# A change to a kernel

A Trainium2 kernel in Tile for eight cores. Each change is traced through the code before it is run; then its result is given, and at the end why.

## The inputs

From the reference program:

~~~python
D_MODEL = 1024
BATCH = 1
SEQ = 256
DEPTH = 2
N_A_LAYERS = DEPTH // 2
N_B_LAYERS = DEPTH - N_A_LAYERS
EPS = 1e-6
D_RNN = D_MODEL
RG_HEADS = 4
RG_BLOCK = D_RNN // RG_HEADS
CONV_W = 4
RG_C = 8.0
HEAD_DIM = 128
N_HEADS = D_MODEL // HEAD_DIM
D_ATT = N_HEADS * HEAD_DIM
MOBA_BLOCK = 256
MOBA_TOPK = 3
Q_CHUNK = 16
NEG_INF = -1e30
kernel_name = 'hawk_moba_yoco_hybrid'
_drawn_inputs = setup_float32
def setup_float32(seed: int = 0) -> dict:
    key = jax.random.key(0)
    ks = jax.random.split(key, 24)
    f32 = jnp.float32
    def nrm(k, shape, scale):
        return scale * jax.random.normal(k, shape, f32)
    a0 = jax.random.uniform(ks[12], (N_A_LAYERS, D_RNN), f32, 0.9, 0.999)
    s0 = a0 ** (1.0 / RG_C)
    return {
        'x': nrm(ks[0], (BATCH, SEQ, D_MODEL), 1.0),
        'c': nrm(ks[1], (BATCH, D_MODEL), 1.0),
        'mod_w': nrm(ks[2], (DEPTH, D_MODEL, 3 * D_MODEL), 0.5 * D_MODEL ** -0.5),
        'mod_b': nrm(ks[3], (DEPTH, 3 * D_MODEL), 0.02),
        'norm_g': 1.0 + nrm(ks[4], (DEPTH, D_MODEL), 0.02),
        'rg_w_in': nrm(ks[5], (N_A_LAYERS, D_MODEL, 2 * D_RNN), D_MODEL ** -0.5),
        'rg_conv_w': nrm(ks[6], (N_A_LAYERS, CONV_W, D_RNN), CONV_W ** -0.5),
        'rg_conv_b': nrm(ks[7], (N_A_LAYERS, D_RNN), 0.01),
        'rg_w_a': nrm(ks[8], (N_A_LAYERS, RG_HEADS, RG_BLOCK, RG_BLOCK), RG_BLOCK ** -0.5),
        'rg_b_a': nrm(ks[9], (N_A_LAYERS, D_RNN), 0.01),
        'rg_w_x': nrm(ks[10], (N_A_LAYERS, RG_HEADS, RG_BLOCK, RG_BLOCK), RG_BLOCK ** -0.5),
        'rg_b_x': nrm(ks[11], (N_A_LAYERS, D_RNN), 0.01),
        'rg_lambda': jnp.log(s0) - jnp.log1p(-s0),
        'rg_w_out': nrm(ks[13], (N_A_LAYERS, D_RNN, D_MODEL), D_RNN ** -0.5),
        'kv_norm_g': 1.0 + nrm(ks[14], (D_MODEL,), 0.02),
        'kv_mod_w': nrm(ks[15], (D_MODEL, 2 * D_MODEL), 0.5 * D_MODEL ** -0.5),
        'kv_mod_b': nrm(ks[16], (2 * D_MODEL,), 0.02),
        'w_kv': nrm(ks[17], (D_MODEL, 2 * D_ATT), D_MODEL ** -0.5),
        'att_w_in': nrm(ks[18], (N_B_LAYERS, D_MODEL, 2 * D_ATT), D_MODEL ** -0.5),
        'att_w_out': nrm(ks[19], (N_B_LAYERS, D_ATT, D_MODEL), D_ATT ** -0.5),
        'final_norm_g': 1.0 + nrm(ks[20], (D_MODEL,), 0.02),
    }
def setup_float32(seed=0):
    import zlib
    import numpy as np
    out = dict(_drawn_inputs(seed))
    spreads = {}
    factors = {'norm_g': 8.0,
     'rg_conv_b': 7.406,
     'rg_b_a': 8.0,
     'rg_b_x': 8.0,
     'kv_norm_g': 8.0,
     'kv_mod_b': 8.0,
     'final_norm_g': 2.957}
    for name, (base, spread) in spreads.items():
        noise = np.random.default_rng([zlib.crc32(name.encode()), seed]).standard_normal(out[name].shape)
        drawn = base * np.exp(spread * noise) if base else spread * noise
        out[name] = jnp.asarray(drawn.astype(out[name].dtype))
    for name, factor in factors.items():
        out[name] = (out[name] * factor).astype(out[name].dtype)
    return out
def setup_inputs():
    return {k: jnp.asarray(v).astype(jnp.bfloat16) for k, v in setup_float32(0).items()}
~~~

## The kernel

This version passes the check below.

~~~python
import concourse.bass as bass
from concourse import mybir
from concourse.libnrt import PhysicalAddress, get_dma_mask_from_physical, logical_to_physical_core_id
AF = mybir.ActivationFunctionType
ALU = mybir.AluOpType
AX = mybir.AxisListType
BF = mybir.dt.bfloat16
F32 = mybir.dt.float32
F16 = mybir.dt.float16
ALL = ("core_a", "core_b", "hbm")
G8 = [list(range(8))]
EPS = 1e-6
YS = 1.0 / 16
SC = 128.0 ** -0.5
def input_shard_spec():
    return {
        "c": (None, ALL),
        "mod_w": (None, ALL, None),
        "kv_mod_w": (ALL, None),
        "rg_conv_w": (None, None, ("core_a", "core_b")),
        "rg_conv_b": (None, ("core_a", "core_b")),
        "rg_w_a": (None, ("core_a", "core_b"), None, "hbm"),
        "rg_w_x": (None, ("core_a", "core_b"), None, "hbm"),
        "rg_b_a": (None, ALL),
        "rg_b_x": (None, ALL),
        "rg_lambda": (None, ALL),
        "rg_w_out": (None, None, ALL),
    }
def kernel(tc, ins, outs):
    nc = tc.nc
    with tc.tile_pool(name="sb", bufs=1) as sb, tc.tile_pool(
        name="ps", bufs=1, space=bass.MemoryType.PSUM
    ) as ps, tc.manual_schedule():
        _body(tc, nc, sb, ps, ins, outs)
def _body(tc, nc, sb, ps, ins, outs):
    V, S, P, T, Q = nc.vector, nc.scalar, nc.gpsimd, nc.tensor, nc.sync
    def st(name, shape, dt=BF):
        return sb.tile(list(shape), dt, name=name)
    def pt(name, shape, bank, dt=F32):
        return ps.tile(list(shape), dt, name=name, tag=f"b{bank}")
    def after(ins_, dep):
        tc.add_manual_dep(
            ins_.ins, dep.ins.name,
            mybir.DependencyInfo(mybir.DependencyClass.Sync, mybir.DependencyReason.DATA),
            reason="pace the loads",
        )
        return ins_
    cT = st("cT", [128, 1])
    wm0 = st("wm0", [128, 2048])
    xs = st("xs", [128, 2, 1024])
    prm = st("prm", [48, 128])
    prg = st("prg", [16, 128])
    prc = st("prc", [16, 128])
    prk = st("prk", [32, 128])
    wu = st("wu", [128, 8, 256])
    wg = st("wg", [128, 8, 128])
    wa = st("wa", [128, 2, 128])
    wx = st("wx", [128, 2, 128])
    wmr = st("wmr", [128, 6144])
    wo = st("wo", [128, 8, 128])
    wk = st("wk", [128, 4, 8, 128])
    w2 = st("w2", [128, 8, 1024])
    fg = st("fg", [128, 256])
    m0a = st("m0a", [128, 8, 16], F32)
    mra = st("mra", [128, 8, 40], F16)
    mga = st("mga", [128, 8, 8], F32)
    ya = [st(f"ya{h}", [128, 8, 128], F16) for h in range(2)]
    xa = st("xa", [128, 8, 2, 128], F16)
    sa = st("sa", [8, 2, 128])
    xr = st("xr", [128, 8, 32], F16)
    oa = st("oa", [128, 8, 32], F16)
    fa = [st(f"fa{h}", [128, 4, 256]) for h in range(2)]
    with tc.collective(
        replica_groups=G8,
        shared_outs=[t[:] for t in (m0a, mra, mga, ya[0], ya[1], xa, sa, xr, oa, *fa)],
        sems=13,
    ) as cc:
        _rest(**locals())
    outv = outs[0][0].rearrange("(h r s) (j c) -> h j s r c", h=2, s=32, j=4)
    for h in range(2):
        for j in range(4):
            (Q if j % 2 == 0 else S).dma_start(out=outv[h, j], in_=fa[h][32 * j : 32 * j + 32, :, :])
def _rest(tc, nc, sb, ps, ins, outs, V, S, P, T, Q, st, pt, after, cT, wm0, xs, prm, prg, prc, prk, wu, wg, wa, wx,
          wmr, wo, wk, w2, fg, m0a, mra, mga, ya, xa, sa, xr, oa, fa, cc):
    S.dma_start(out=cT[:], in_=ins["c"].rearrange("a p -> p a"))
    Q.dma_start(out=wm0[:], in_=ins["mod_w"][0, :, 0:2048])
    Q.dma_start(out=prm[0:48, :], in_=ins["mod_b"].rearrange("l (m p) -> (l m) p", p=128))
    xv = ins["x"][0].rearrange("(t p) d -> p t d", p=128)
    for t in range(2):
        Q.dma_start(out=xs[:, t, :], in_=xv[:, t, :])
    S.dma_start(out=prg[:], in_=ins["norm_g"].rearrange("l (m p) -> (l m) p", p=128))
    S.preload_act_table_set("natural_log_exp_and_others")
    wz = st("wz", [128, 512])
    V.memset(wz[:], 0.0)
    ones = st("ones", [128, 128])
    V.memset(ones[:], 1.0)
    inv = st("inv", [8, 128])
    V.memset(inv[:], 1.0 / 1024)
    epsc = st("epsc", [128, 1], F32)
    V.memset(epsc[:], EPS)
    us = st("us", [128, 2, 260], F16)
    V.memset(us[:, :, 0:3], 0.0)
    ident = st("ident", [128, 128])
    P.affine_select(
        out=ident[:], in_=ones[:], pattern=[[1, 128]], compare_op=ALU.is_equal,
        fill=0.0, base=0, channel_multiplier=-1,
    )
    rows = {}
    at = 0
    for name, ap in (
        ("conv_w", ins["rg_conv_w"][0].rearrange("j (h p) -> (j h) p", p=128)),
        ("conv_b", ins["rg_conv_b"].rearrange("a (h p) -> (a h) p", p=128)),
        ("lam", ins["rg_lambda"]),
        ("b_a", ins["rg_b_a"]),
        ("b_x", ins["rg_b_x"]),
    ):
        n = ap.shape[0]
        rows[name] = (at, at + n)
        P.dma_start(out=prc[at : at + n, :], in_=ap[:, :])
        at += n
    nprc = at
    mkq = st("mkq", [128, 128])
    P.affine_select(
        out=mkq[:], in_=wz[:, 0:128], pattern=[[-1, 128]], compare_op=ALU.is_ge,
        fill=-1e30, base=0, channel_multiplier=1,
    )
    misc = pt("misc", [128, 512], 4)
    def warm(n, bank, cols=256):
        spare = pt("spare", [128, 256], bank)
        for _ in range(n):
            T.matmul(spare[:, 0:cols], lhsT=wz[:, 0:128], rhs=wz[:, 0:cols], start=True, stop=True)
    pid = Q.partition_id()
    vpid = V.partition_id()
    w_in = ins["rg_w_in"][0].rearrange("(k p) c -> p k c", p=128)
    def load_u(k):
        return Q.dma_start(out=wu[:, k : k + 4, :], in_=w_in[:, k : k + 4, bass.ds((pid // 2) * 256, 256)])
    load_u(0)
    warm(14, 6)
    ce = st("ce", [128, 1], F32)
    V.tensor_scalar(ce[:], cT[:], -80.0, None, ALU.max)
    S.activation(ce[:], ce[:], AF.Exp, scale=-1.0)
    id8 = st("id8", [48, 48])
    V.tensor_scalar(id8[:], ident[0:48, 0:48], 0.125, None, ALU.mult)
    V.tensor_scalar(ce[:], ce[:], 1.0, None, ALU.add)
    V.reciprocal(ce[:], ce[:])
    cs = st("cs", [128, 1], F16)
    V.tensor_tensor(cs[:], ce[:], cT[:], ALU.mult)
    for h in range(2):
        V.memset(fa[h][:], 0.0)
    pr = st("pr", [128, 16], F32)
    ng = st("ng", [128, 16], F32)
    def par(name, a=0, b=None):
        lo, hi = rows[name]
        return pr[:, lo + a : (hi if b is None else lo + b)]
    if True:
        sems = list(cc.sems)
        def ag(dst, src, pat="R p f -> S p R f", **kw):
            sem = sems.pop(0)
            inc = cc.remote_dma_broadcast_einops(dst, src, remote_sem=sem, repeat=pat, **kw)
            cc.wait_inc(sem, inc, acquire=[dst])
        def a2a(dst, src):
            sem = sems.pop(0)
            inc = cc.remote_dma_broadcast_einops(
                dst[:], src.rearrange("p (S s) -> p S s", S=8), remote_sem=sem, rearrange="R p S s -> S p R s")
            cc.wait_inc(sem, inc, acquire=[dst[:]])
        def gather_rank0(dst, src):
            pair = [sems.pop(0), sems.pop(0)]
            for arm in tc.SwitchCoreId([mybir.EngineType.Pool], n=128):
                r, base = arm.logical % 8, arm.logical - arm.logical % 8
                to = PhysicalAddress.from_phys(logical_to_physical_core_id(base, arm.node_id_4), node_id=arm.node_id_4)
                masks = [
                    get_dma_mask_from_physical(logical_to_physical_core_id(base + i, arm.node_id_4), to.phys)
                    for i in range(8)
                ]
                cc.remote_dma(dst[r // 4][:, r % 4, :], src, remote_sem=pair[r // 4], pid=to.pnc, routing_id=to.rid,
                              dma_engine_mask=masks[r])
                if r == 0:
                    for h in range(2):
                        cc.wait_inc(pair[h], sum(m.bit_count() for m in masks[4 * h : 4 * h + 4]), acquire=[dst[h][:]])
        ngp = pt("ngp", [128, 16], 5)
        T.matmul(ngp[:], lhsT=prg[:], rhs=ident[0:16, 0:16], start=True, stop=True)
        V.tensor_copy(ng[:], ngp[:])
        T.matmul(misc[:, 128:144], lhsT=prm[0:48, :], rhs=id8[:, 0:16], start=True, stop=False)
        for m in range(16):
            mv = T.matmul(misc[:, 128 + m : 129 + m], lhsT=wm0[:, 128 * m : 128 * m + 128], rhs=cs[:], start=False, stop=(m == 15))
        m0s = st("m0s", [128, 16], F32)
        V.tensor_copy(m0s[:, 0:8], misc[:, 128:136])
        V.scalar_tensor_tensor(m0s[:, 8:16], misc[:, 136:144], 0.125, ng[:, 0:8], ALU.add, ALU.mult)
        ag(m0a[:], m0s[:])
        after(load_u(4), mv)
        Q.dma_start(out=wg[:], in_=w_in[:, :, bass.ds(pid * 128 + 1024, 128)])
        Q.dma_start(out=wa[:], in_=ins["rg_w_a"][0, 0].rearrange("(h p) c -> p h c", p=128))
        Q.dma_start(out=wx[:], in_=ins["rg_w_x"][0, 0].rearrange("(h p) c -> p h c", p=128))
        Q.dma_start(out=wmr[:, 0:1024], in_=ins["mod_w"][0, :, 2048:3072])
        Q.dma_start(out=wmr[:, 1024:3072], in_=ins["mod_w"][1, :, 0:2048])
        Q.dma_start(out=prk[0:16, :], in_=ins["kv_mod_b"].rearrange("(m p) -> m p", p=128))
        Q.dma_start(out=prk[16:24, :], in_=ins["kv_norm_g"].rearrange("(m p) -> m p", p=128))
        Q.dma_start(out=wmr[:, 3072:5120], in_=ins["kv_mod_w"][:, :])
        Q.dma_start(out=wo[:], in_=ins["rg_w_out"][0].rearrange("(p k) c -> p k c", k=8))
        w_qg = ins["att_w_in"][0].rearrange("(k p) (t c) -> p k t c", p=128, t=2)
        w_kv = ins["w_kv"].rearrange("(k p) (t c) -> p k t c", p=128, t=2)
        def load_k(i, a=0, b=8):
            src, t = ((w_qg, 0), (w_kv, 0), (w_kv, 1), (w_qg, 1))[i]
            return Q.dma_start(out=wk[:, i, a:b, :], in_=src[:, a:b, t, bass.ds(pid * 128, 128)])
        load_k(0)
        load_k(1)
        Q.dma_start(out=wmr[:, 5120:6144], in_=ins["mod_w"][1, :, 2048:3072])
        ss = st("ss", [128, 3], F32)
        sqj = st("sqj", [128, 2, 1024])
        S.activation(sqj[:, 0, :], xs[:, 0, :], AF.Square, accum_out=ss[:, 0:1])
        V.scalar_tensor_tensor(sqj[:, 1, 0:512], xs[:, 1, 0:512], 1.0, xs[:, 1, 0:512], ALU.mult, ALU.mult, accum_out=ss[:, 1:2])
        S.activation(sqj[:, 1, 512:1024], xs[:, 1, 512:1024], AF.Square, accum_out=ss[:, 2:3])
        xT = []
        for b in range(4):
            xT.append(pt(f"xT{b}", [128, 2, 256], b))
        for t in range(2):
            for k in range(8):
                T.matmul(xT[k // 2][:, k % 2, 128 * t : 128 * t + 128], lhsT=xs[:, t, 128 * k : 128 * k + 128],
                         rhs=ident[:], start=True, stop=True)
        prp = pt("prp", [128, 16], 7)
        T.matmul(prp[:, 0:nprc], lhsT=prc[0:nprc, :], rhs=ident[0:nprc, 0:nprc], start=True, stop=True)
        warm(2, 6)
        m0 = st("m0", [128, 16], F32)
        V.tensor_reduce(m0[:], m0a[:].rearrange("p r m -> p m r"), AX.X, ALU.add)
        mh = st("mh", [128, 8], F16)
        V.tensor_copy(mh[:], m0[:, 0:8])
        rs = st("rs", [128, 2], F32)
        dg = st("dg", [128, 2, 128], F16)
        hT = [st(f"hT{k}", [128, 256], F16) for k in range(8)]
        def scale_h(k, eng):
            src = xT[k // 2][:, k % 2, :]
            if eng is V:
                V.tensor_scalar(hT[k][:], src, m0[:, 8 + k : 9 + k], None, ALU.mult)
            else:
                S.activation(hT[k][:], src, AF.Copy, scale=m0[:, 8 + k : 9 + k])
        y_ = st("spy", [128, 2], F32)
        sp = st("sp", [128, 1], F32)
        dgc = st("dgc", [128, 8, 128])
        cw = st("cw", [128, 2], F32)
        rsb = st("rsb", [128, 256], F32)
        cb = st("cb", [128, 2], F32)
        hb = st("hb", [128, 2], F32)
        scale_h(0, V)
        scale_h(2, S)
        V.tensor_tensor(ss[:, 1:2], ss[:, 1:2], ss[:, 2:3], ALU.add)
        scale_h(1, V)
        scale_h(3, S)
        V.tensor_copy(pr[:, 0:nprc], prp[:, 0:nprc])
        scale_h(6, S)
        S.activation(rs[:], ss[:, 0:2], AF.Ln, scale=1.0 / 1024, bias=epsc[:])
        S.activation(rs[:], rs[:], AF.Exp, scale=-0.5)
        scale_h(4, V)
        V.tensor_scalar(y_[:, 0:1], par("lam"), -1.0, None, ALU.mult)
        scale_h(5, V)
        V.tensor_tensor(sp[:], y_[:, 0:1], par("lam"), ALU.min)
        scale_h(7, S)
        for t in range(2):
            V.tensor_scalar(dg[:, t, :], ident[:], rs[:, t : t + 1], None, ALU.mult)
        S.activation(sp[:], sp[:], AF.Exp)
        S.activation(sp[:], sp[:], AF.Ln, bias=1.0)
        for i in (1, 3, 5, 7):
            V.tensor_scalar(dgc[:, i, :], ident[:], par("conv_w", i, i + 1), None, ALU.mult)
        for i in (0, 2, 4):
            P.tensor_scalar(dgc[:, i, :], ident[:], par("conv_w", i, i + 1), None, ALU.mult)
        V.tensor_reduce(cw[:], pr[:, 0:8].rearrange("p (j h) -> p h j", h=2), AX.X, ALU.add)
        up = [pt("upA", [128, 256], 5), pt("upB", [128, 256], 6)]
        gp = pt("gp", [128, 256], 7)
        rsp = pt("rsp", [128, 256], 0)
        bup = misc[:, 160:162]
        def shift_u(ks):
            for h in range(2):
                for k in ks:
                    T.matmul(bup[:, h : h + 1], lhsT=wu[:, k, 128 * h : 128 * h + 128], rhs=mh[:, k : k + 1],
                             start=(k == 0 and h == 0), stop=(k == 7 and h == 1))
        shift_u(range(4))
        ORD = (0, 2, 1, 3, 6, 4, 7, 5)
        for k in ORD:
            if k == 5:
                for t in range(2):
                    T.matmul(rsp[:, 128 * t : 128 * t + 128], lhsT=ones[:], rhs=dg[:, t, :], start=True, stop=True)
            for h in range(2):
                T.matmul(up[h][:], lhsT=wu[:, k, 128 * h : 128 * h + 128], rhs=hT[k][:], start=(k == 0), stop=(k == 5))
        S.activation(rsb[:], rsp[:], AF.Copy)
        S.preload_act_table_set("exp_and_others")
        shift_u(range(4, 8))
        bgp = pt("bgp", [128, 1], 1)
        for k in range(8):
            T.matmul(bgp[:], lhsT=wg[:, k, :], rhs=mh[:, k : k + 1], start=(k == 0), stop=(k == 7))
        for k in range(4):
            T.matmul(gp[:], lhsT=wg[:, k, :], rhs=hT[k][:], start=(k == 0), stop=False)
        for h in (1, 0):
            V.tensor_tensor(us[:, h, 3:259], up[h][:], rsb[:], ALU.mult)
            V.tensor_scalar(us[:, h, 0:3], bup[:, h : h + 1].to_broadcast([128, 3]), -1.0, None, ALU.mult)
        for h in (1, 0):
            V.scalar_tensor_tensor(cb[:, h : h + 1], cw[:, h : h + 1], bup[:, h : h + 1], par("conv_b", h, h + 1),
                                   ALU.mult, ALU.add)
        uc = st("uc", [128, 2, 256], F16)
        V.tensor_scalar(dgc[:, 6, :], ident[:], par("conv_w", 6, 7), None, ALU.mult)
        cps = []
        for h in (1, 0):
            cp = pt(f"cp{h}", [128, 256], 2 + h)
            for j in range(4):
                T.matmul(cp[:], lhsT=dgc[:, 2 * j + h, :], rhs=us[:, h, j : j + 256], start=(j == 0), stop=(j == 3))
            cps.append(cp)
        S.activation(uc[:, 1, :], cps[0][:], AF.Identity, bias=cb[:, 1:2])
        V.tensor_scalar(uc[:, 0, :], cps[1][:], cb[:, 0:1], None, ALU.add)
        for k in range(4, 8):
            T.matmul(gp[:], lhsT=wg[:, k, :], rhs=hT[k][:], start=False, stop=(k == 7))
        rp = pt("rp", [128, 256], 5)
        ip = pt("ip", [128, 256], 6)
        T.matmul(rp[:], lhsT=wa[:, 1, :], rhs=uc[:, 1, :], start=True, stop=False)
        T.matmul(ip[:], lhsT=wx[:, 1, :], rhs=uc[:, 1, :], start=True, stop=False)
        T.matmul(rp[:], lhsT=wa[:, 0, :], rhs=uc[:, 0, :], start=False, stop=True)
        T.matmul(ip[:], lhsT=wx[:, 0, :], rhs=uc[:, 0, :], start=False, stop=True)
        gs_ = st("gs_", [128, 256], F32)
        bg = st("bg", [128, 2], F32)
        V.tensor_tensor(gs_[:], gp[:], rsb[:], ALU.mult)
        V.tensor_scalar(bg[:, 1:2], bgp[:], 0.5, None, ALU.mult)
        V.tensor_scalar(hb[:], pr[:, rows["b_a"][0] : rows["b_x"][1]], 0.5, None, ALU.mult)
        V.tensor_copy(bg[:, 0:1], bgp[:])
        V.tensor_scalar(y_[:, 1:2], y_[:, 0:1], 0.0, None, ALU.max)
        V.tensor_tensor(sp[:], sp[:], y_[:, 1:2], ALU.add)
        sp4 = st("sp4", [128, 1], F32)
        V.tensor_scalar(sp4[:], sp[:], -4.0, None, ALU.mult)
        tg = st("tg", [128, 256], F32)
        sg = st("sg", [128, 256], F32)
        tr = st("tr", [128, 256], F32)
        S.activation(tr[:], rp[:], AF.Tanh, scale=0.5, bias=hb[:, 0:1])
        ti = st("ti", [128, 256], F32)
        S.activation(ti[:], ip[:], AF.Tanh, scale=0.5, bias=hb[:, 1:2])
        S.activation(tg[:], gs_[:], AF.Tanh, scale=0.5, bias=bg[:, 1:2])
        aa = st("aa", [128, 256], F32)
        S.activation(aa[:], tr[:], AF.Exp, scale=sp4[:], bias=sp4[:])
        S.preload_act_table_set("sqrt_and_others")
        uo = st("uo", [128, 256], F32)
        V.scalar_tensor_tensor(
            uo[:], ti[:], 1.0, uc[:].rearrange("p h s -> p (h s)")[:, bass.ds((vpid % 2) * 256, 256)], ALU.add, ALU.mult
        )
        a2 = st("a2", [128, 256], F32)
        V.tensor_tensor(a2[:], aa[:], aa[:], ALU.mult)
        V.tensor_scalar(tg[:], tg[:], 1.0, None, ALU.add)
        V.scalar_tensor_tensor(sg[:], gs_[:], bg[:, 0:1], tg[:], ALU.add, ALU.mult)
        xo = st("xo", [128, 2, 128])
        V.tensor_copy(xo[:], xs[:, :, bass.ds(vpid * 128, 128)])
        sq = st("sq", [128, 256], F32)
        for h in range(2):
            sl = slice(128 * h, 128 * h + 128)
            S.activation(sq[:, sl], a2[:, sl], AF.Sqrt, scale=-1.0, bias=1.0)
        S.preload_act_table_set("natural_log_exp_and_others")
        warm(8, 7)
        pkp = pt("pkp", [128, 24], 2)
        T.matmul(pkp[:], lhsT=prk[0:24, :], rhs=ident[0:24, 0:24], start=True, stop=True)
        T.matmul(misc[:, 32:56], lhsT=prm[0:48, :], rhs=id8[:, 16:40], start=True, stop=False)
        T.matmul(misc[:, 56:72], lhsT=prk[0:16, :], rhs=id8[0:16, 0:16], start=False, stop=False)
        for m in range(40):
            T.matmul(misc[:, 32 + m : 33 + m], lhsT=wmr[:, 128 * m : 128 * m + 128], rhs=cs[:], start=False, stop=(m == 39))
        prkT = st("prkT", [128, 8], F32)
        V.tensor_copy(prkT[:], pkp[:, 16:24])
        mrs = st("mrs", [128, 40], F16)
        V.tensor_copy(mrs[:], misc[:, 32:72])
        V.scalar_tensor_tensor(mrs[:, 16:24], misc[:, 48:56], 0.125, ng[:, 8:16], ALU.add, ALU.mult)
        V.scalar_tensor_tensor(mrs[:, 32:40], misc[:, 64:72], 0.125, prkT[:], ALU.add, ALU.mult)
        ag(mra[:], mrs[:])
        bi = st("bi", [128, 256], F32)
        hs = st("hs", [128, 256], F32)
        ys = [st(f"ys{h}", [128, 128], F16) for h in range(2)]
        def y_half(h):
            sl = slice(128 * h, 128 * h + 128)
            V.tensor_tensor_scan(hs[:, sl], aa[:, sl], bi[:, sl], 0.0 if h == 0 else hs[:, 127:128], ALU.mult, ALU.add)
        def y_send(h):
            sl = slice(128 * h, 128 * h + 128)
            yi = V.scalar_tensor_tensor(ys[h][:], hs[:, sl], 0.5 * YS, sg[:, sl], ALU.mult, ALU.mult)
            ag(ya[h][:], ys[h][:], "R (a b) f -> S (R a) b f", sizes={"b": 8})
            return yi
        V.scalar_tensor_tensor(bi[:, 0:128], uo[:, 0:128], 0.5, sq[:, 0:128], ALU.mult, ALU.mult)
        y_half(0)
        V.scalar_tensor_tensor(bi[:, 128:256], uo[:, 128:256], 0.5, sq[:, 128:256], ALU.mult, ALU.mult)
        y_send(0)
        y_half(1)
        yi = y_send(1)
        after(load_k(2, 0, 4), yi)
        xop = pt("xop", [128, 256], 3)
        for t in range(2):
            T.matmul(xop[:, 128 * t : 128 * t + 128], lhsT=xo[:, t, :], rhs=ident[:], start=True, stop=True)
        xoT = st("xoT", [128, 256], F32)
        S.activation(xoT[:], xop[:], AF.Copy)
        mr = st("mr", [128, 40], F32)
        V.tensor_reduce(mr[:], mra[:].rearrange("p r m -> p m r"), AX.X, ALU.add)
        mrb = st("mrb", [128, 40], F16)
        V.tensor_copy(mrb[:], mr[:])
        g0 = st("g0", [128, 1], F32)
        V.tensor_scalar(g0[:], mr[:, bass.ds(vpid, 1)], 1.0 / YS, None, ALU.mult)
        wks = st("wks", [128, 4, 8, 128], F16)
        SCOL = (16, 32, 32, 16)
        HCOL = (8, 24, 24, 8)
        def prescale(eng, i, *ks_):
            for k in ks_:
                m_ = mr[:, SCOL[i] + k : SCOL[i] + k + 1]
                if eng is S:
                    S.activation(wks[:, i, k, :], wk[:, i, k, :], AF.Copy, scale=m_)
                else:
                    eng.tensor_scalar(wks[:, i, k, :], wk[:, i, k, :], m_, None, ALU.mult)
        brp = pt("brp", [128, 128], 7)
        br = st("br", [1, 128], F16)
        prescale(P, 1, 2, 5)
        prescale(S, 1, 1, 4, 6)
        prescale(S, 0, 1, 4, 6)
        prescale(V, 1, 0, 3, 7)
        warm(22, 7)
        x1p = [pt("x1pA", [128, 128], 0), pt("x1pB", [128, 128], 1)]
        x1 = st("x1", [128, 256], F16)
        x1q = st("x1q", [128, 256])
        sqs = st("sqs", [1, 256])
        sqp = pt("sqp", [128, 256], 6)
        for h in range(2):
            sl = slice(128 * h, 128 * h + 128)
            for k in range(8):
                T.matmul(x1p[h][:], lhsT=wo[:, k, :], rhs=ya[h][:, k, :], start=(k == 0), stop=(k == 7))
            V.scalar_tensor_tensor(x1[:, sl], x1p[h][:], g0[:], xoT[:, sl], ALU.mult, ALU.add)
            ag(xa[:, :, h, :], x1[:, sl])
        V.tensor_tensor(x1q[:], x1[:], x1[:], ALU.mult)
        prescale(V, 0, 0, 2, 3, 5, 7)
        sqi = T.matmul(sqp[0:1, :], lhsT=ones[:, 0:1], rhs=x1q[:], start=True, stop=True)
        S.activation(sqs[:], sqp[0:1, :], AF.Copy)
        ag(sa[:].rearrange("p h s -> p (h s)"), sqs[:], "R p f -> S (R p) f")
        a2a(xr, x1[:])
        for k in range(8):
            T.matmul(brp[0:1, :], lhsT=mrb[:, HCOL[0] + k : HCOL[0] + k + 1], rhs=wk[:, 0, k, :],
                     start=(k == 0), stop=(k == 7))
        S.activation(br[:], brp[0:1, :], AF.Copy)
        mgp = misc[:, 176:184]
        T.matmul(mgp, lhsT=prm[0:48, :], rhs=id8[:, 40:48], start=True, stop=False)
        for m in range(8):
            T.matmul(mgp[:, m : m + 1], lhsT=wmr[:, 5120 + 128 * m : 5248 + 128 * m], rhs=cs[:], start=False, stop=(m == 7))
        mgs = st("mgs", [128, 8], F32)
        V.tensor_copy(mgs[:], mgp)
        ag(mga[:], mgs[:])
        prescale(V, 2, 0, 1, 2, 3)
        sco = pt("sco", [128, 3, 128], 0)
        T.matmul(sco[:, 0, :], lhsT=ident[:], rhs=mkq[:], start=True, stop=False)
        T.matmul(sco[:, 2, :], lhsT=ident[:], rhs=mkq[:], start=False, stop=False)
        warm(4, 5)
        after(load_k(2, 4, 8), sqi)
        load_k(3)
        w2v = ins["att_w_out"][0].rearrange("(k p) c -> p k c", p=128)
        for k in (0, 2, 4, 6):
            Q.dma_start(out=w2[:, k : k + 2, :], in_=w2v[:, k : k + 2, :])
        for j in range(4):
            Q.dma_start(
                out=fg[32 * j : 32 * j + 32, :],
                in_=ins["final_norm_g"][256 * j : 256 * j + 256].unsqueeze(0).to_broadcast([32, 256]),
            )
        s1p = pt("s1p", [128, 256], 1)
        qp, kp, gp2 = pt("qp", [128, 256], 2), pt("kp", [128, 256], 3), pt("gp2", [128, 256], 5)
        vp = pt("vp", [128, 2, 128], 6)
        lnv = st("lnv", [128, 256], F32)
        r1b = st("r1b", [128, 256], F16)
        sd = st("sd", [1, 256], F16)
        qs, ks = st("qs", [128, 256], F16), st("ks", [128, 256], F16)
        vs = st("vs", [128, 2, 128], F16)
        g2 = st("g2", [128, 256], F32)
        rc = st("rc", [128, 2], F32)
        def xk(k):
            return xa[:, k, :, :].rearrange("p h s -> p (h s)")
        for i, dst in ((1, kp), (0, qp)):
            for k in range(8):
                T.matmul(dst[:, 0:128], lhsT=wks[:, i, k, :], rhs=xa[:, k, 0, :], start=(k == 0), stop=False)
        T.matmul(s1p[:], lhsT=inv[:], rhs=sa[:].rearrange("p h s -> p (h s)"), start=True, stop=True)
        for i, dst in ((1, kp), (0, qp)):
            for k in range(8):
                T.matmul(dst[:, 128:256], lhsT=wks[:, i, k, :], rhs=xa[:, k, 1, :], start=False, stop=(i == 1 and k == 7))
        S.activation(lnv[:], s1p[:], AF.Ln, bias=epsc[:])
        S.activation(r1b[:], lnv[:], AF.Exp, scale=-0.5)
        S.preload_act_table_set("exp_and_others")
        V.scalar_tensor_tensor(sd[:], s1p[0:1, :], EPS, r1b[0:1, :], ALU.add, ALU.mult)
        T.matmul(qp[:], lhsT=br[0:1, :], rhs=sd[:], start=False, stop=True)
        V.tensor_tensor(ks[:], kp[:], r1b[:], ALU.mult)
        V.scalar_tensor_tensor(qs[:], qp[:], SC, r1b[:], ALU.mult, ALU.mult)
        for t in range(2):
            T.matmul(misc[:, t : t + 1], lhsT=r1b[0:1, 128 * t : 128 * t + 128], rhs=ones[0:1, 0:1], start=True, stop=True)
        bcp = pt("bcp", [128, 2], 7)
        bc = st("bc", [128, 2], F32)
        def shift_c(i):
            for k in range(8):
                T.matmul(bcp[:, i - 2 : i - 1], lhsT=wk[:, i, k, :], rhs=mrb[:, HCOL[i] + k : HCOL[i] + k + 1],
                         start=(k == 0), stop=(k == 7))
        shift_c(2)
        prescale(S, 3, 1, 4, 6)
        prescale(V, 3, 0, 2, 3, 5, 7)
        T.matmul(sco[:, 1, :], lhsT=qs[:, 128:256], rhs=ks[:, 0:128], start=False, stop=False)
        T.matmul(sco[:, 2, :], lhsT=qs[:, 128:256], rhs=ks[:, 128:256], start=False, stop=False)
        T.matmul(sco[:, 0, :], lhsT=qs[:, 0:128], rhs=ks[:, 0:128], start=False, stop=True)
        for k in range(8):
            T.matmul(gp2[:], lhsT=wks[:, 3, k, :], rhs=xk(k), start=(k == 0), stop=(k == 7))
        shift_c(3)
        nm = st("nm", [128, 2], F32)
        ls = st("ls", [128, 2], F32)
        pe = st("pe", [128, 3, 128])
        V.tensor_reduce(nm[:, 1:2], sco[:, 1:3, :], AX.XY, ALU.max, negate=True)
        V.tensor_reduce(nm[:, 0:1], sco[:, 0, :], AX.X, ALU.max, negate=True)
        S.activation(pe[:, 1:3, :], sco[:, 1:3, :], AF.Exp, bias=nm[:, 1:2], accum_out=ls[:, 1:2])
        S.activation(pe[:, 0, :], sco[:, 0, :], AF.Exp, bias=nm[:, 0:1], accum_out=ls[:, 0:1])
        prescale(V, 2, 4, 5, 6, 7)
        V.tensor_copy(rc[:], misc[:, 0:2])
        tg2 = st("tg2", [128, 256], F32)
        bh = st("bh", [128, 1], F32)
        V.tensor_tensor(g2[:], gp2[:], r1b[:], ALU.mult)
        V.tensor_scalar(bh[:], bcp[:, 1:2], 0.5, None, ALU.mult)
        V.tensor_copy(bc[:], bcp[:])
        li = st("li", [128, 2], F32)
        dl = st("dl", [128, 2, 128])
        pT = st("pT", [128, 3, 128])
        pTp = [pt("pTp0", [128, 128], 0), pt("pTp1", [128, 2, 128], 1)]
        def vproj(t):
            for k in range(8):
                T.matmul(vp[:, t, :], lhsT=xa[:, k, t, :], rhs=wks[:, 2, k, :], start=(k == 0), stop=(k == 7))
        for t in (1, 0):
            V.reciprocal(li[:, t : t + 1], ls[:, t : t + 1])
            V.tensor_scalar(dl[:, t, :], ident[:], li[:, t : t + 1], None, ALU.mult)
        S.activation(tg2[:], g2[:], AF.Tanh, scale=0.5, bias=bh[:])
        gb2 = st("gb2", [128, 256], F32)
        V.tensor_scalar(gb2[:], g2[:], bc[:, 1:2], 0.5 * YS, ALU.add, ALU.mult)
        sg2 = st("sg2", [128, 256], F32)
        V.scalar_tensor_tensor(sg2[:], tg2[:], 1.0, gb2[:], ALU.add, ALU.mult)
        vproj(0)
        vproj(1)
        S.activation(vs[:, 0, :], vp[:, 0, :], AF.Copy, scale=rc[:, 0:1])
        for i in (1, 2):
            T.matmul(pTp[1][:, i - 1, :], lhsT=pe[:, i, :], rhs=dl[:, 1, :], start=True, stop=True)
        T.matmul(pTp[0][:], lhsT=pe[:, 0, :], rhs=dl[:, 0, :], start=True, stop=True)
        S.activation(vs[:, 1, :], vp[:, 1, :], AF.Copy, scale=rc[:, 1:2])
        V.tensor_copy(pT[:, 1:3, :], pTp[1][:])
        S.activation(pT[:, 0, :], pTp[0][:], AF.Copy)
        S.preload_act_table_set("natural_log_exp_and_others")
        op = pt("op", [128, 256], 2)
        T.matmul(op[:, 128:256], lhsT=vs[:, 0, :], rhs=pT[:, 1, :], start=True, stop=False)
        T.matmul(op[:, 128:256], lhsT=vs[:, 1, :], rhs=pT[:, 2, :], start=False, stop=False)
        T.matmul(op[:, 0:128], lhsT=vs[:, 0, :], rhs=pT[:, 0, :], start=False, stop=True)
        warm(8, 5)
        og = st("og", [128, 256], F16)
        V.scalar_tensor_tensor(og[:], op[:], bc[:, 0:1], sg2[:], ALU.add, ALU.mult)
        a2a(oa, og[:])
        mg = st("mg", [128, 8], F16)
        mgf = st("mgf", [128, 8], F32)
        V.tensor_reduce(mgf[:], mga[:].rearrange("p r m -> p m r"), AX.X, ALU.add)
        V.tensor_copy(mg[:], mgf[:])
        gbp = pt("gbp", [128, 256], 5)
        for j in range(4):
            for kk in range(2):
                c0 = 2 * j + kk
                T.matmul(gbp[32 * j : 32 * j + 32, 128 * kk : 128 * kk + 128],
                         lhsT=mg[:, c0 : c0 + 1].to_broadcast([128, 32]), rhs=ident[:], start=True, stop=True,
                         tile_position=(0, 32 * j))
        gb = st("gb", [128, 256], F32)
        S.activation(gb[:], gbp[:], AF.Copy, scale=1.0 / YS)
        xrp = pt("xrp", [128, 256], 6)
        for j in range(4):
            for kk in range(2):
                T.matmul(xrp[32 * j : 32 * j + 32, 128 * kk : 128 * kk + 128], lhsT=xr[:, 2 * j + kk, :], rhs=ident[:],
                         start=True, stop=True, tile_position=(0, 32 * j))
        xrs = st("xrs", [128, 256], F16)
        S.activation(xrs[:], xrp[:], AF.Copy)
        blk = st("blk", [128, 4, 32], F32)
        blk1 = st("blk1", [128, 32], F32)
        V.tensor_reduce(blk1[:], ident[:].rearrange("p (a c) -> p c a", a=4), AX.X, ALU.add)
        for a in range(4):
            V.tensor_copy(blk[:, a, :], blk1[:])
        fp = pt("fp", [128, 256], 7)
        for k in range(8):
            for j in range(4):
                T.matmul(fp[32 * j : 32 * j + 32, :], lhsT=oa[:, k, :], rhs=w2[:, k, 256 * j : 256 * j + 256],
                         start=(k == 0), stop=(k == 7), tile_position=(0, 32 * j))
        x2 = st("x2", [128, 256], F16)
        V.tensor_tensor(x2[:], fp[:], gb[:], ALU.mult)
        V.tensor_tensor(x2[:], x2[:], xrs[:], ALU.add)
        x2q = st("x2q", [128, 256])
        s2 = st("s2", [128, 1], F32)
        V.scalar_tensor_tensor(x2q[:], x2[:], 1.0, x2[:], ALU.mult, ALU.mult, accum_out=s2[:])
        T.matmul(misc[:, 200:201], lhsT=blk[:].rearrange("p a c -> p (a c)"), rhs=s2[:], start=True, stop=True)
        x2f = st("x2f", [128, 256], F16)
        V.tensor_tensor(x2f[:], x2[:], fg[:], ALU.mult)
        r2 = st("r2", [128, 1], F32)
        S.activation(r2[:], misc[:, 200:201], AF.Ln, scale=1.0 / 1024, bias=epsc[:])
        S.activation(r2[:], r2[:], AF.Exp, scale=-0.5)
        ob = st("ob", [128, 256])
        V.tensor_scalar(ob[:], x2f[:], r2[:], None, ALU.mult)
        gather_rank0(fa, ob[:])
~~~

## The check

Each version is built for the chip and then run in the instruction-level simulator with its race detector on. The run must end, and the outputs must be finite and agree with the reference within bounds. A version can fail by a data race, a semaphore race, a deadlock, NaN or inf, wrong values, a read of memory that it has not written, or a refusal by the build. The simulator fills memory that was never written with NaN and refuses most reads of bytes that still belong to an earlier tile. Tile gives a tile its slot at its first write; tiles of one tag take their slots in the order in which the code first writes them, while other ready work may be reordered; a deadlock over slots is found when the kernel is built.

## Change 1, to the kernel above

~~~diff
--- before.py
+++ after.py
@@ -1,6 +1,5 @@
 import concourse.bass as bass
 from concourse import mybir
-from concourse.libnrt import PhysicalAddress, get_dma_mask_from_physical, logical_to_physical_core_id
 AF = mybir.ActivationFunctionType
 ALU = mybir.AluOpType
 AX = mybir.AxisListType
@@ -69,22 +68,21 @@
     sa = st("sa", [8, 2, 128])
     xr = st("xr", [128, 8, 32], F16)
     oa = st("oa", [128, 8, 32], F16)
-    fa = [st(f"fa{h}", [128, 4, 256]) for h in range(2)]
+    fa = [st(f"fa{j}", [128, 2, 256]) for j in range(4)]
     with tc.collective(
         replica_groups=G8,
         shared_outs=[t[:] for t in (m0a, mra, mga, ya[0], ya[1], xa, sa, xr, oa, *fa)],
-        sems=13,
+        sems=14,
     ) as cc:
         _rest(**locals())
-    outv = outs[0][0].rearrange("(h r s) (j c) -> h j s r c", h=2, s=32, j=4)
-    for h in range(2):
-        for j in range(4):
-            (Q if j % 2 == 0 else S).dma_start(out=outv[h, j], in_=fa[h][32 * j : 32 * j + 32, :, :])
+    outv = outs[0][0].rearrange("(p b) (j c) -> j p b c", b=2, j=4)
+    for j in range(4):
+        (Q, S)[j % 2].dma_start(out=outv[j], in_=fa[j][:])
 def _rest(tc, nc, sb, ps, ins, outs, V, S, P, T, Q, st, pt, after, cT, wm0, xs, prm, prg, prc, prk, wu, wg, wa, wx,
           wmr, wo, wk, w2, fg, m0a, mra, mga, ya, xa, sa, xr, oa, fa, cc):
     S.dma_start(out=cT[:], in_=ins["c"].rearrange("a p -> p a"))
-    Q.dma_start(out=wm0[:], in_=ins["mod_w"][0, :, 0:2048])
-    Q.dma_start(out=prm[0:48, :], in_=ins["mod_b"].rearrange("l (m p) -> (l m) p", p=128))
+    for h in range(2):
+        Q.dma_start(out=wm0[:, 1024 * h : 1024 * h + 1024], in_=ins["mod_w"][0, :, 1024 * h : 1024 * h + 1024])
     xv = ins["x"][0].rearrange("(t p) d -> p t d", p=128)
     for t in range(2):
         Q.dma_start(out=xs[:, t, :], in_=xv[:, t, :])
@@ -105,6 +103,7 @@
         out=ident[:], in_=ones[:], pattern=[[1, 128]], compare_op=ALU.is_equal,
         fill=0.0, base=0, channel_multiplier=-1,
     )
+    P.dma_start(out=prm[0:48, :], in_=ins["mod_b"].rearrange("l (m p) -> (l m) p", p=128))
     rows = {}
     at = 0
     for name, ap in (
@@ -145,8 +144,6 @@
     V.reciprocal(ce[:], ce[:])
     cs = st("cs", [128, 1], F16)
     V.tensor_tensor(cs[:], ce[:], cT[:], ALU.mult)
-    for h in range(2):
-        V.memset(fa[h][:], 0.0)
     pr = st("pr", [128, 16], F32)
     ng = st("ng", [128, 16], F32)
     def par(name, a=0, b=None):
@@ -163,26 +160,12 @@
             inc = cc.remote_dma_broadcast_einops(
                 dst[:], src.rearrange("p (S s) -> p S s", S=8), remote_sem=sem, rearrange="R p S s -> S p R s")
             cc.wait_inc(sem, inc, acquire=[dst[:]])
-        def gather_rank0(dst, src):
-            pair = [sems.pop(0), sems.pop(0)]
-            for arm in tc.SwitchCoreId([mybir.EngineType.Pool], n=128):
-                r, base = arm.logical % 8, arm.logical - arm.logical % 8
-                to = PhysicalAddress.from_phys(logical_to_physical_core_id(base, arm.node_id_4), node_id=arm.node_id_4)
-                masks = [
-                    get_dma_mask_from_physical(logical_to_physical_core_id(base + i, arm.node_id_4), to.phys)
-                    for i in range(8)
-                ]
-                cc.remote_dma(dst[r // 4][:, r % 4, :], src, remote_sem=pair[r // 4], pid=to.pnc, routing_id=to.rid,
-                              dma_engine_mask=masks[r])
-                if r == 0:
-                    for h in range(2):
-                        cc.wait_inc(pair[h], sum(m.bit_count() for m in masks[4 * h : 4 * h + 4]), acquire=[dst[h][:]])
         ngp = pt("ngp", [128, 16], 5)
         T.matmul(ngp[:], lhsT=prg[:], rhs=ident[0:16, 0:16], start=True, stop=True)
         V.tensor_copy(ng[:], ngp[:])
-        T.matmul(misc[:, 128:144], lhsT=prm[0:48, :], rhs=id8[:, 0:16], start=True, stop=False)
         for m in range(16):
-            mv = T.matmul(misc[:, 128 + m : 129 + m], lhsT=wm0[:, 128 * m : 128 * m + 128], rhs=cs[:], start=False, stop=(m == 15))
+            mv = T.matmul(misc[:, 128 + m : 129 + m], lhsT=wm0[:, 128 * m : 128 * m + 128], rhs=cs[:], start=(m == 0), stop=False)
+        T.matmul(misc[:, 128:144], lhsT=prm[0:48, :], rhs=id8[:, 0:16], start=False, stop=True)
         m0s = st("m0s", [128, 16], F32)
         V.tensor_copy(m0s[:, 0:8], misc[:, 128:136])
         V.scalar_tensor_tensor(m0s[:, 8:16], misc[:, 136:144], 0.125, ng[:, 0:8], ALU.add, ALU.mult)
@@ -450,6 +433,7 @@
                 out=fg[32 * j : 32 * j + 32, :],
                 in_=ins["final_norm_g"][256 * j : 256 * j + 256].unsqueeze(0).to_broadcast([32, 256]),
             )
+        prescale(V, 2, 4, 5, 6, 7)
         s1p = pt("s1p", [128, 256], 1)
         qp, kp, gp2 = pt("qp", [128, 256], 2), pt("kp", [128, 256], 3), pt("gp2", [128, 256], 5)
         vp = pt("vp", [128, 2, 128], 6)
@@ -486,11 +470,12 @@
                          start=(k == 0), stop=(k == 7))
         shift_c(2)
         prescale(S, 3, 1, 4, 6)
-        prescale(V, 3, 0, 2, 3, 5, 7)
+        prescale(P, 3, 2, 5, 7)
+        prescale(V, 3, 0, 3)
         T.matmul(sco[:, 1, :], lhsT=qs[:, 128:256], rhs=ks[:, 0:128], start=False, stop=False)
         T.matmul(sco[:, 2, :], lhsT=qs[:, 128:256], rhs=ks[:, 128:256], start=False, stop=False)
         T.matmul(sco[:, 0, :], lhsT=qs[:, 0:128], rhs=ks[:, 0:128], start=False, stop=True)
-        for k in range(8):
+        for k in (0, 3, 2, 1, 4, 5, 6, 7):
             T.matmul(gp2[:], lhsT=wks[:, 3, k, :], rhs=xk(k), start=(k == 0), stop=(k == 7))
         shift_c(3)
         nm = st("nm", [128, 2], F32)
@@ -500,7 +485,6 @@
         V.tensor_reduce(nm[:, 0:1], sco[:, 0, :], AX.X, ALU.max, negate=True)
         S.activation(pe[:, 1:3, :], sco[:, 1:3, :], AF.Exp, bias=nm[:, 1:2], accum_out=ls[:, 1:2])
         S.activation(pe[:, 0, :], sco[:, 0, :], AF.Exp, bias=nm[:, 0:1], accum_out=ls[:, 0:1])
-        prescale(V, 2, 4, 5, 6, 7)
         V.tensor_copy(rc[:], misc[:, 0:2])
         tg2 = st("tg2", [128, 256], F32)
         bh = st("bh", [128, 1], F32)
@@ -520,8 +504,6 @@
         S.activation(tg2[:], g2[:], AF.Tanh, scale=0.5, bias=bh[:])
         gb2 = st("gb2", [128, 256], F32)
         V.tensor_scalar(gb2[:], g2[:], bc[:, 1:2], 0.5 * YS, ALU.add, ALU.mult)
-        sg2 = st("sg2", [128, 256], F32)
-        V.scalar_tensor_tensor(sg2[:], tg2[:], 1.0, gb2[:], ALU.add, ALU.mult)
         vproj(0)
         vproj(1)
         S.activation(vs[:, 0, :], vp[:, 0, :], AF.Copy, scale=rc[:, 0:1])
@@ -530,6 +512,8 @@
         T.matmul(pTp[0][:], lhsT=pe[:, 0, :], rhs=dl[:, 0, :], start=True, stop=True)
         S.activation(vs[:, 1, :], vp[:, 1, :], AF.Copy, scale=rc[:, 1:2])
         V.tensor_copy(pT[:, 1:3, :], pTp[1][:])
+        sg2 = st("sg2", [128, 256], F32)
+        V.scalar_tensor_tensor(sg2[:], tg2[:], 1.0, gb2[:], ALU.add, ALU.mult)
         S.activation(pT[:, 0, :], pTp[0][:], AF.Copy)
         S.preload_act_table_set("natural_log_exp_and_others")
         op = pt("op", [128, 256], 2)
@@ -584,4 +568,5 @@
         S.activation(r2[:], r2[:], AF.Exp, scale=-0.5)
         ob = st("ob", [128, 256])
         V.tensor_scalar(ob[:], x2f[:], r2[:], None, ALU.mult)
-        gather_rank0(fa, ob[:])
+        for j in range(4):
+            ag(fa[j][:], ob[32 * j : 32 * j + 32, :], "R (a b) f -> S (R a) b f", sizes={"b": 2})
~~~

### Trace

1. Hunks in order.
 - The `concourse.libnrt` import goes.
 - `fa` changes from two `[128, 4, 256]` to four `[128, 2, 256]` BF tiles; `sems` goes from 13 to 14; the output view and its stores change from eight to four.
 - The `wm0` load is split at column 1024, and the `prm` load moves from Q to P, after `ident`.
 - The `V.memset(fa[h][:], 0.0)` lines and `gather_rank0` go.
 - The `misc[:, 128:144]` group (bank 4) puts its `prm` matmul last, with `start=(m == 0)` on the columns.
 - `prescale(V, 2, 4, 5, 6, 7)` moves before `s1p`.
 - `prescale(V, 3, ...)` is divided between P and V; the `gp2` loop uses order 0, 3, 2, 1, 4, 5, 6, 7.
 - `sg2` moves behind the `pT[:, 1:3, :]` copy.
 - Four `ag(fa[j][:], ...)` replace the gather.

2. Import and names. `PhysicalAddress`, `get_dma_mask_from_physical` and `logical_to_physical_core_id` occurred only in `gather_rank0`, which is gone along with its call. No use remains. The `wait_inc` calls on `pair[h]` leave together with their increments.

3. Semaphore count. Pops now: `m0a` 1, `mra` 2, `ya[0]` 3, `ya[1]` 4, `xa` h=0 5, `xa` h=1 6, `sa` 7, `xr` 8, `mga` 9, `oa` 10, `fa` 11 to 14. That is 14 pops against `sems=14`. The earlier kernel popped 10 + 2 = 12 against 13. Is the extra one a reserve that `cc.sems` does not hand out? The printed code says `sems = list(cc.sems)` and nothing subtracts one, so 14 requested reads as 14 listed; the old value then left one unused. The inside of `tc.collective` is left out, so a small doubt remains. Each gather has its own semaphore and its own `wait_inc(sem, inc, acquire=[dst])`, so no two transfers fill one count.

4. `fa` space: old 2 × 4 × 256 × 2 = 4096 bytes per partition; new 4 × 2 × 256 × 2 = 4096. No growth.

5. Removed memset: who writes `fa` before the final stores? Formerly only rank 0 received data, so the memset gave the other cores finite bytes. Now each call broadcasts to every `S`. Source `ob[32j:32j+32, :]` is `(a b) f` with b=2, hence a=16, f=256. The destination is `(R a)` = 8 × 16 = 128 partitions, b=2, f=256, which fills `[128, 2, 256]` completely. The tile needs no local first write: `xa` and `oa` are also only remote-written and appear in `shared_outs`, as `*fa` does. All four tiles are waited on with `acquire` before the stores after the `with`.

6. Row mapping. Core R owns tokens 32R to 32R+31, since `a2a` cuts `src` into `(S s)` with s of 32. `fp[32j+s, :]` uses `w2` columns 256j to 256j+255, so `ob` partition 32j+s is token 32R+s, column block j. With s = 2a+b it lands at partition 16R+a, slot b. The store view `(p b) (j c) -> j p b c` gives row 2(16R+a)+b = 32R+s. Trips: R=0, s=0 gives row 0; R=3, s=17 (a=8, b=1) gives partition 56 and row 113 = 96+17; R=7, s=31 (a=15, b=1) gives partition 127 and row 255. Columns for j=3 start at 768. All correct.

7. Does the source split `(a b)` step partitions in a later dimension? The Trainium skill, in its DMA page, warns that an SBUF-side DMA whose later dim steps whole partitions builds but mis-addresses. On the source side `(a b)` is consecutive partitions with step one, so the walk a, b, f is the same element order as partition, f; it can be given as 32 partitions by 256. On the destination side a is partition and b is an offset of 256 elements within the row, which is legal. The helper's lowering is left out, but `ya` asks for the same shape of pattern with b=8 and its values feed every output. The start partition 32j differs, and it merely offsets dim 0. Both dtypes are BF, so no cast arises.

8. `wm0` halves: columns 0:1024 and 1024:2048. Matmul m=0 reads 0:128, m=7 reads 896:1024, m=8 reads 1024:1152, m=15 reads 1920:2048. Every byte is loaded, and Tile records each dependency.

9. `prm` on P: is it written before its first read? `P.dma_start(out=prm[0:48, :], ...)` precedes the first read, `lhsT=prm[0:48, :]` with `id8[:, 0:16]`, in the code; a plain DMA is legal from GpSimd. Its later readers at `id8[:, 16:40]` and `id8[:, 40:48]` come after it. In P's queue it stands behind the `affine_select` that writes `ident`, which needs `ones` from V. No cycle.

10. Written bits in bank 4. At m=0, `start=True` writes column 128. The Trainium skill's PSUM page says `first_mm` clears the bits of the whole 2 KiB bank over the written quadrants, not its data. M is 128, so all four quadrants are cleared, and column 128 is set. At m=1, column 129 has a clear bit and is overwritten, even over NaN. At m=8 column 136 and at m=15 column 143 are likewise overwritten. The closing `prm` matmul covers 128:144 with all bits set and adds. PE matmuls complete in program order. No other group is open in `misc` then: columns 160:162 come with `shift_u`, 32:72 later. The sum equals the old one. `m0s` reads after the last matmul.
 `after(load_u(4), mv)` still names the m=15 matmul; it only paces the load.

11. Early `prescale(V, 2, 4, 5, 6, 7)`: is `wk[:, 2, 4:8]` loaded, and can V block for ever? `after(load_k(2, 4, 8), sqi)` stands above it. `sqi` needs `x1q`, an earlier V instruction. Q's preceding loads depend on `mv` and `yi`, both earlier. The scale `mr[:, 36:40]` is long written. V waits forward only; no cycle.

12. `prescale(P, 3, 2, 5, 7)`: `tensor_scalar` with SBUF input, SBUF output and an F32 pointer scalar, so GpSimd touches no PSUM. Coverage of `wks[:, 3]`: S 1, 4, 6; P 2, 5, 7; V 0, 3; all eight once. If P also carries the collective work, it stands behind `mga`, whose sends on all cores precede this point and do not need `gp2`. The following P work, sending `oa`, needs `gp2` through `sg2`, but stands after the prescale. No cycle. Cross-core Q7 staleness would need a partition written by another Q7 core; here each lane reads `wk` and `mr`, written by DMA and V.

13. `gp2` order: first k=0 has `start`, last k=7 has `stop`; k=3, 2, 1, 4, 5, 6 fall between. All eight terms accumulate into bank 5.

14. `sg2` move: V first waits for `pTp[1]`, which needs `pe` from S and `dl` from V, neither needing `sg2`. Its reader `og` is still later. `tg2` and `gb2` have their own tags and remain intact. Banks are unchanged.

15. Weighing. The numerical regroupings hold, no read lacks a writer, and no queue waits backwards. The riskiest new access is the final read of `fa[j]` without a memset; it closes by `ag(fa[j][:], ob[32 * j : 32 * j + 32, :], ...)`, which fills all 128 partitions on each core and waits on its own semaphore. The residual doubts are the builder's semaphore allotment and the einops helper's lowering. The forecast is a pass.

Verdict before the run: it passes the check (chance of passing: 88 in 100).

### Result

The version passed the check.

## Why change 1 passed

A near version read memory that it had not written, or went out of bounds:

~~~text
concourse.bass_interp.WorkerFailure: Worker process crashed during simulation: 3 (exit code 1), 4 (exit code 1), 5 (exit code 1), 6 (exit code 1), 7 (exit code 1), 8 (exit code 1)
Worker 3 raised RuntimeError: Attempt to read data for sbuf tensor wk_115 (id: 19) accessed memory that's uninitialized
(The other workers' errors are in this exception's `raised`, and on stderr.)
~~~

From that version to this one:

~~~diff
--- before.py
+++ after.py
@@ -419,5 +419,5 @@
         V.tensor_copy(mgs[:], mgp)
         ag(mga[:], mgs[:])
-        prescale(V, 2, 0, 1, 2, 3, 4, 5, 6, 7)
+        prescale(V, 2, 0, 1, 2, 3)
         sco = pt("sco", [128, 3, 128], 0)
         T.matmul(sco[:, 0, :], lhsT=ident[:], rhs=mkq[:], start=True, stop=False)
@@ -434,4 +434,5 @@
                 in_=ins["final_norm_g"][256 * j : 256 * j + 256].unsqueeze(0).to_broadcast([32, 256]),
             )
+        prescale(V, 2, 4, 5, 6, 7)
         s1p = pt("s1p", [128, 256], 1)
         qp, kp, gp2 = pt("qp", [128, 256], 2), pt("kp", [128, 256], 3), pt("gp2", [128, 256], 5)
~~~

The most breakable edge is the V read of `wk[:, 2, 4:8]`. The change moves `prescale(V, 2, 4, 5, 6, 7)` far earlier, from after the softmax exponentials to just before `s1p`. It still stands below `after(load_k(2, 4, 8), sqi)`, the only line that fills `wk[:, 2, 4:8, :]`; `load_k(2, 0, 4)` fills only 0 to 3. Tile records a read-after-write only on a write traced earlier, so the V multiplies wait for that load. `sqi` needs `x1q`, computed by V before the prescale, so no cycle forms.

The near version put 4, 5, 6, 7 in the call right after `ag(mga[:], mgs[:])`, above that load. No earlier write of these bytes existed to wait on, and the load became a later write. Its message, uninitialized memory in `wk_115`, fits: the message names only the tensor, but the two versions differ only in where these four multiplies stand, so the prescale's read of `wk[:, i, k, :]` with i=2 and k from 4 is the access.

The other new risk, `fa` without its memset, holds because the four broadcasts fill 8 × 16 = 128 partitions of each tile on every core, and `acquire` makes the final stores wait.

The deciding rule is tracing order, from the code and Tile's dependency tracking. A run on the chip is not run.

The trace in hindsight. The forecast was right. Step 11 decided it: it quoted `after(load_k(2, 4, 8), sqi)` as standing above the moved prescale and found the path to `sqi` acyclic. Step 15 ranked `fa[j]` as the riskiest access; the near run broke on `wk` instead, whose closing line step 11 had.

The recounts agree: 14 pops against 14 semaphores, 12 against 13 before; 4096 bytes of `fa` either way; rows 0, 113 and 255.



Step 3 rested on the unprinted allotment of `cc.sems`, step 7 on the unprinted einops lowering. The result settles both for the builder and simulator; the start at partition 32j on a chip is not run.

To carry over. When a consumer is moved earlier in a Tile kernel, find the load that fills exactly the slices it reads and check that this load is still written above it; a load below becomes a later write, not something to wait for.
